# A change to a kernel

A Trainium2 kernel in Tile. Each change is traced through the code before it is run; then its result is given, and at the end why.

## The inputs

From the reference program:

~~~python
D_MODEL = 1024
BATCH = 1
SEQ = 1024
DEPTH = 1
CHUNK = 64
HEAD_DIM = 64
N_HEADS_A = 8
N_HEADS_B = 8
D_A = N_HEADS_A * HEAD_DIM
D_B = N_HEADS_B * HEAD_DIM
D_MIX = D_A + D_B
N_LEFT_CHUNKS = 8
BAND_CHUNKS = N_LEFT_CHUNKS + 1
REL_CLIP = 128
Q_BLOCK = 128
D_FF = 2816
CONV_WIDTH = 3
LN_EPS = 1e-5
DEEPNORM_ALPHA = (2.0 * DEPTH) ** 0.25
DEEPNORM_BETA = (8.0 * DEPTH) ** -0.25
PROJ_COLS = 3 * D_A + N_HEADS_A + 3 * D_B
SPLITS = (D_A, 2 * D_A, 3 * D_A, 3 * D_A + N_HEADS_A,
          3 * D_A + N_HEADS_A + D_B, 3 * D_A + N_HEADS_A + 2 * D_B)
GRID_W = 64
CTX_LEN = 256
N_MIXERS = 3
EPS = 1e-6
D_FF_2 = 4 * D_MODEL
N_DIRS = 2
GLA_HEADS = 4
GLA_DK = D_MODEL // 2
GLA_DV = D_MODEL
GLA_HK = GLA_DK // GLA_HEADS
GLA_HV = GLA_DV // GLA_HEADS
GLA_IN = 2 * GLA_DK + 2 * GLA_DV
GLA_GATE_RANK = 16
GLA_TAU = 16.0
GLA_CHUNK = 64
MLSTM_HEADS = 4
MLSTM_INNER = 2 * D_MODEL
MLSTM_HD = MLSTM_INNER // MLSTM_HEADS
MLSTM_QKV_BLOCK = 4
MLSTM_CONV = 4
MLSTM_CHUNK = 64
def setup_inputs(seed=0):
    out = dict(first_inputs(seed))
    for name, value in second_inputs(seed + 1).items():
        if name != "x":
            out[name + "_2"] = value
    return out
def setup_inputs(seed=0):
    import zlib
    import numpy as np
    out = dict(_drawn_inputs(seed))
    spreads = {}
    factors = {'rel_bias': 5.62,
     'conv_b': 5.966,
     'ctx_2': 3.249,
     'c_ctx_2': 5.108,
     'ada_b_2': 3.26,
     'norm1_g_2': 7.005,
     'norm2_g_2': 19.476,
     'gla_b_a_2': 5.903,
     'gla_g_head_2': 8.0,
     'final_g_2': 7.728}
    for name, (base, spread) in spreads.items():
        noise = np.random.default_rng([zlib.crc32(name.encode()), seed]).standard_normal(out[name].shape)
        drawn = base * np.exp(spread * noise) if base else spread * noise
        out[name] = jnp.asarray(drawn.astype(out[name].dtype))
    for name, factor in factors.items():
        out[name] = (out[name] * factor).astype(out[name].dtype)
    return out
~~~

## The kernel

This version passes the check below. Parts that the changes do not touch are left out, as marked.

~~~python
from collections import deque
from contextlib import ExitStack
import numpy as np
import concourse.bass as bass
import concourse.tile as tile
from concourse import mybir
from concourse.masks import make_identity
F32 = mybir.dt.float32
F32R = mybir.dt.float32r
BF16 = mybir.dt.bfloat16
AF = mybir.ActivationFunctionType
ALU = mybir.AluOpType
PSUM = bass.MemoryType.PSUM
P = 128
D = 1024
T = 1024
NT = T // P
KD = D // P
BIG = 3.0e38
LN_EPS = 1e-5
EPS = 1e-6
ALPHA = 2.0 ** 0.25
DFF = 2816
NCH = DFF // P
NMLP = 4096 // P
LAG = 2
CTXSHARE = 60000
CTXL = 256
HV = 256
QSC = 128.0 ** -0.5
TAU = 16.0
def drain(gen):
    for _ in gen:
        pass
def merge(gens):
    live = [[g, float(total), 0.0] for g, total in gens]
    while live:
        s = min(live, key=lambda e: e[2] / e[1])
        try:
            s[2] += next(s[0]) or 1.0
        except StopIteration:
            live.remove(s)
def build(tc, I, out, dbg=None, stop=None):
    nc = tc.nc
    PE, ACT, DVE, POOL, SP = nc.tensor, nc.scalar, nc.vector, nc.gpsimd, nc.sync
    ctx = ExitStack()
    def pool(stack, name, bufs, **kw):
        return stack.enter_context(tc.tile_pool(name=name, bufs=bufs, **kw))
# ... lines 49 to 52 left out
    banks = {}
    def set_banks(st, n, plan):
        banks.clear()
        for tag, (width, bufs, uses) in plan.items():
            pl = pool(st, f"ps{n}{tag}", bufs, space=PSUM)
            for u in uses.split():
                banks[u] = (pl, tag, 512 * width)
    def acc(use, n=512):
        pl, tag, width = banks[use]
        return pl.tile([P, width], F32, tag=tag, name=use)[:, 0:n]
    ident = const.tile([P, P], F32, name="ident")
    ones = const.tile([P, 1], F32, name="ones")
    mhalf = const.tile([P, 1], F32, name="mhalf")
    POOL.memset(mhalf, -0.5)
    hi = actp.tile([P, KD, T], F32R, name="act_hi")
    lo = actp.tile([P, KD, T], F32R, name="act_lo")
    def split(raw, h, l, scale=None):
        if scale is None:
            ACT.copy(h, raw)
            DVE.tensor_tensor(out=l, in0=raw, in1=h, op=ALU.subtract)
        else:
            ACT.activation(h, raw, AF.Identity, scale=scale)
            DVE.scalar_tensor_tensor(out=l, in0=raw, scalar=scale, in1=h, op0=ALU.mult, op1=ALU.subtract)
    def wlist(name):
        a = I[name]
        n = int(np.prod(a.shape[:-2]))
        if len(a.shape) == 4:
            a = a.rearrange("a b p n -> (a b) p n")
        return [a[i] for i in range(n)]
    def w_get(ap):
        n = ap.shape[-1]
        r = rawp.tile([P, n], F32, tag="raw", name="raw")
        SP.dma_start(out=r, in_=ap)
        h = wp.tile([P, n], F32R, tag="wh", name="wh")
        l = wp.tile([P, n], F32R, tag="wl", name="wl")
        split(r, h, l)
        return h, l
    def mm3(o, ah, al, bh, bl, first, last):
        PE.matmul(out=o, lhsT=ah, rhs=bh, start=first, stop=False)
        PE.matmul(out=o, lhsT=ah, rhs=bl, start=False, stop=False)
        PE.matmul(out=o, lhsT=al, rhs=bh, start=False, stop=last)
    vec = {n: const.tile([P, 8], F32, name=f"v_{n}") for n in ("gs1", "sh1", "gsc", "shc", "gs2", "sh2")}
    ng = const.tile([P, 2, 8], F32, name="ng")
    adab = const.tile([P, 6, 8], F32, name="adab")
    ghead = const.tile([P, 8], F32, name="ghead")
    cs = const.tile([P, 16], F32, name="cs")
    convc = const.tile([P, 2 * NCH, 4], F32, name="convc")
    SP.dma_start(out=convc, in_=I["conv"])
    SP.dma_start(out=ng, in_=I["norms"])
    SP.dma_start(out=adab, in_=I["ada_b_p"])
    SP.dma_start(out=ghead, in_=I["ghead"])
    SP.dma_start(out=cs, in_=I["cs"])
    m2d = tc.dram_tile([P, D], F32, name="m2d")
    m5d = tc.dram_tile([P, D], F32, name="m5d")
    def ada(v, c0, n, ar, ac):
        accs = [ac.tile([P, n], F32, tag="acc", name="ada_acc")]
        if v < 2:
            accs.append(ac.tile([P, n], F32, tag="acc2", name="ada_acc2"))
        for k in range(KD):
            w = ar.tile([P, n], F32, tag="w", name="ada_w")
            SP.dma_start(out=w, in_=I["ada_w"][2 * v + c0 // 512, k][:, c0 % 512:c0 % 512 + n])
            for i, a in enumerate(accs):
                s = cs[:, 8 * i + k:8 * i + k + 1]
                if k == 0:
                    DVE.tensor_scalar(out=a, in0=w, scalar1=s, scalar2=None, op0=ALU.mult)
                else:
                    DVE.scalar_tensor_tensor(out=a, in0=w, scalar=s, in1=a, op0=ALU.mult, op1=ALU.add)
            yield 1
        if v in (2, 5):
            psum = acc("ada", n)
            PE.matmul(out=psum, lhsT=ones.to_broadcast([P, P]), rhs=accs[0], start=True, stop=True)
            o = ac.tile([P, n], F32, tag="acc2", name="ada_o")
            cols = slice(c0, c0 + n)
            SP.dma_start(out=o, in_=I["ada_b"][v:v + 1, cols].to_broadcast([P, n]))
            DVE.tensor_tensor(out=o, in0=o, in1=psum, op=ALU.add)
            SP.dma_start(out=(m2d if v == 2 else m5d)[:, cols], in_=o)
        else:
            hs = slice(c0 // P, (c0 + n) // P)
            for i, a in enumerate(accs):
                psum = acc("ada", n // P)
                for j in range(n // P):
                    PE.matmul(out=psum[:, j:j + 1], lhsT=a[:, j * P:j * P + P], rhs=ones, start=True, stop=True)
                d = vec[{0: ("sh1", "shc"), 1: ("gs1", "gsc"), 3: ("sh2",), 4: ("gs2",)}[v][i]][:, hs]
                DVE.tensor_tensor(out=d, in0=psum, in1=adab[:, v, hs], op=ALU.add)
                if v in (1, 4):
                    DVE.scalar_tensor_tensor(out=d, in0=d, scalar=1.0, in1=ng[:, 0 if v == 1 else 1, hs], op0=ALU.add, op1=ALU.mult)
        yield 1
    ydram = [tc.dram_tile([P, T], F32, name=f"ydram{p}") for p in range(6)]
    def attention_phase():
        st = ExitStack()
        set_banks(st, "a", {"S": (1, 3, "S"), "tp": (1, 2, "ptp ada"), "mm": (1, 2, "proj"), "y": (1, 1, "y")})
        vp = pool(st, "vp", 1)
        qkp = pool(st, "qk", 2)
        pp = pool(st, "pp", 4)
        ptp = pool(st, "pt", 4)
        bp = pool(st, "bp", 2)
        yp = pool(st, "yp", 1)
        sm = pool(st, "sm", 4)
        f1 = pool(st, "f1", 1)
        ar = pool(st, "ar0", 2)
        Wqk, Wv = wlist("wqk"), wlist("wv")
        Wv0 = wlist("wv0")
        pair = {}
        V = [None] * NT
        def q_out(p, half, psum):
            X0, X1 = pair[p][:2]
            c = slice(half * 512, half * 512 + 512)
            a, b = slice(0, 64), slice(64, 128)
            ACT.activation(X0[a, c], psum[a], AF.Copy, scale=-0.125)
            ACT.activation(X1[b, c], psum[b], AF.Copy, scale=-0.125)
            DVE.scalar_tensor_tensor(out=X0[b, c], in0=psum[a], scalar=-0.125, in1=X0[a, c], op0=ALU.mult, op1=ALU.subtract)
            DVE.scalar_tensor_tensor(out=X1[a, c], in0=psum[b], scalar=-0.125, in1=X1[b, c], op0=ALU.mult, op1=ALU.subtract)
        def k_out(p, half, psum):
            Y0, Y1, Dk = pair[p][2:]
            c = slice(half * 512, half * 512 + 512)
            a, b = slice(0, 64), slice(64, 128)
            ACT.copy(Dk[:, c], psum)
            DVE.tensor_copy(out=Y0[b, c], in_=Dk[a, c])
            DVE.tensor_copy(out=Y1[a, c], in_=Dk[b, c])
            DVE.tensor_tensor(out=Y0[a, c], in0=psum[a], in1=Dk[a, c], op=ALU.subtract)
            DVE.tensor_tensor(out=Y1[b, c], in0=psum[b], in1=Dk[b, c], op=ALU.subtract)
        def alloc_pair(p):
            pair[p] = [qkp.tile([P, T], F32R, tag=n, name=n) for n in ("X0", "X1", "Y0", "Y1", "Dk")]
        def qk_proj(p):
            alloc_pair(p)
            for n, which in enumerate((q_out, k_out)):
                wh, wl = w_get(Wqk[2 * p + n])
                for half in range(2):
                    c = slice(half * 512, half * 512 + 512)
                    psum = acc("proj")
                    for k in range(KD):
                        kc = slice(k * P, k * P + P)
                        mm3(psum, wh[:, kc], wl[:, kc], hi[:, k, c], lo[:, k, c], k == 0, k == KD - 1)
                        if k % 2 == 1:
                            yield 1300
                    which(p, half, psum)
        zt = f1.tile([P, NT * 8], F32, name="zt")
        def v_proj(g):
            w2 = [w_get(Wv0[i] if g == 0 else Wv[2 * g - 2 + i]) for i in range(2)]
            n = 264 if g == 0 else 256
            for t in range(NT):
                tc_ = slice(t * P, t * P + P)
                psum = acc("proj", n)
                for k in range(KD):
                    wh, wl = w2[k // 4]
                    kc = slice((k % 4) * n, (k % 4) * n + n)
                    PE.matmul(out=psum, lhsT=hi[:, k, tc_], rhs=wh[:, kc], start=(k == 0), stop=False)
                    PE.matmul(out=psum, lhsT=hi[:, k, tc_], rhs=wl[:, kc], start=False, stop=False)
                    PE.matmul(out=psum, lhsT=lo[:, k, tc_], rhs=wh[:, kc], start=False, stop=(k == KD - 1))
                v = vp.tile([P, 4, 2, 64], F32R, tag=f"v{t}", name=f"v{t}")
                V[t] = v
                pv = psum[:, 0:256].rearrange("p (h d) -> p h d", h=4)
                ACT.copy(v[:, :, 0, :], pv)
                DVE.tensor_tensor(out=v[:, :, 1, :], in0=pv, in1=v[:, :, 0, :], op=ALU.subtract)
                if g == 0:
                    ACT.copy(zt[:, t * 8:t * 8 + 8], psum[:, 256:264])
                yield 2600
        alloc_pair(0)
        (qh, ql), (kh, kl) = w_get(Wqk[0]), w_get(Wqk[1])
        pq, pk = [acc("proj") for _ in range(2)], [acc("ptp") for _ in range(2)]
        for k in range(KD):
            r = pp.tile([P, T], F32, tag="P", name="xraw")
# ... lines 215 to 221 left out
        identb = f1.tile([P, P], BF16, name="identb")
        maskb = f1.tile([P, P], BF16, name="maskb")
        make_identity(nc, ident)
        DVE.tensor_copy(out=identb, in_=ident)
        POOL.memset(maskb, 0.0)
        POOL.affine_select(out=maskb, in_=maskb, pattern=[[-1, P]], compare_op=ALU.is_ge, fill=BIG, base=0, channel_multiplier=1)
        POOL.memset(ones, 1.0)
        sel8 = f1.tile([64, 8], F32R, name="sel8")
        selt = f1.tile([64, 8], F32, name="selt")
        DVE.tensor_copy(out=selt, in_=ident[0:64, 0:8])
        DVE.tensor_copy(out=selt[32:64], in_=ident[32:64, 32:40])
        DVE.tensor_copy(out=sel8, in_=selt)
        bf = f1.tile([8, 1], F32, name="bf")
        SP.dma_start(out=bf, in_=I["b_forget"])
# ... lines 236 to 238 left out
        cums = f1.tile([64, T], F32R, name="cums")
        def forget_sums():
            fa = pp.tile([P, T], F32, tag="P", name="fa")[0:8]
            fb = pp.tile([P, T], F32, tag="P", name="fb")[0:8]
            POOL.memset(cums.bitcast(F32), 0.0)
            for half in range(2):
                c = slice(half * 512, half * 512 + 512)
# ... lines 246 to 250 left out
                ACT.activation(fa[:, c], z8, AF.Abs, bias=bf)
                DVE.tensor_scalar(out=fb[:, c], in0=z8, scalar1=bf, scalar2=0.0, op0=ALU.add, op1=ALU.min)
            ACT.activation(fa, fa, AF.Exp, scale=-1.0)
            ACT.activation(fa, fa, AF.Ln, bias=1.0)
            DVE.tensor_tensor(out=fb, in0=fb, in1=fa, op=ALU.subtract)
            DVE.tensor_tensor_scan(out=fa, data0=ones[0:8].to_broadcast([8, T]), data1=fb, initial=0.0, op0=ALU.mult, op1=ALU.add)
            ACT.copy(cums[0:8], fa)
            DVE.tensor_tensor(out=cums[32:40], in0=fa, in1=cums[0:8], op=ALU.subtract)
        bias = {}
        def make_bias(h):
            bt = bp.tile([P, T], F32, tag="bias", name="bias")
            if h >= 8:
                for half in range(2):
                    c = slice(half * 512, half * 512 + 512)
                    psum = acc("S")
                    PE.matmul(out=psum, lhsT=sel8[:, h - 8:h - 7].to_broadcast([64, P]), rhs=cums[:, c], start=True, stop=True)
                    ACT.copy(bt[:, c], psum)
            else:
                SP.dma_start(out=bt[:, 0:640], in_=I["relb"][h])
                POOL.tensor_scalar(out=bt[:, 0:640], in0=bt[:, 0:640], scalar1=-1.0, scalar2=None, op0=ALU.mult)
                POOL.memset(bt[0:64, 576:640], BIG)
                POOL.memset(bt[64:128, 0:64], BIG)
            bias[h] = bt
        ytile = {}
        Pt = {}
        yacc = {}
        def keys(h, t):
            return 0 if h >= 8 else max(0, t - 4)
        def stage_qk(h, j, i):
            t = 2 * j + i
            X0, X1, Y0, Y1, Dk = pair[h // 2]
            X, Y = (X0, Y0) if h % 2 == 0 else (X1, Y1)
            rows = slice(0, 64) if h % 2 == 0 else slice(64, 128)
            k0 = keys(h, t)
            W = (t + 1 - k0) * P
            tq = slice(t * P, t * P + P)
            Pm = pp.tile([P, T], F32, tag="P", name="P")
            mx = sm.tile([P, 4], F32, tag="mx", name="mx")
            b0 = 0 if h >= 8 else 640 - W
            cuts = [0, W] if W <= 512 else [0, P * ((W // P + 1) // 2), W]
            for n, (c0, c1) in enumerate(zip(cuts, cuts[1:])):
                S = acc("S", c1 - c0)
                kc = slice(k0 * P + c0, k0 * P + c1)
                PE.matmul(out=S, lhsT=X[:, tq], rhs=Y[:, kc], start=True, stop=False)
                diag = h >= 8 and c1 == W
                PE.matmul(out=S, lhsT=X[rows, tq], rhs=Dk[rows, kc], start=False, stop=not diag)
                if diag:
                    PE.matmul(out=S[:, c1 - c0 - P:c1 - c0], lhsT=identb, rhs=maskb, start=False, stop=True)
                DVE.tensor_tensor_reduce(out=Pm[:, c0:c1], in0=S, in1=bias[h][:, b0 + c0:b0 + c1], scale=1.0,
                                         scalar=BIG if n == 0 else mx[:, 3:4], op0=ALU.add, op1=ALU.min,
                                         accum_out=mx[:, 0:1] if c1 == W else mx[:, 3:4])
            ACT.activation(Pm[:, 0:W], Pm[:, 0:W], AF.Exp, bias=mx[:, 0:1], scale=-1.0, accum_out=mx[:, 1:2])
            DVE.reciprocal(out=mx[:, 2:3], in_=mx[:, 1:2])
            POOL.tensor_scalar(out=Pm[:, 0:W], in0=Pm[:, 0:W], scalar1=mx[:, 2:3], scalar2=0.0, op0=ALU.mult, op1=ALU.add)
            Pt[h, t] = Pm
        def items(h, j):
            t0, t1 = 2 * j, 2 * j + 1
            a0, a1 = keys(h, t0), keys(h, t1)
            full = [kb for kb in range(min(a0, a1), t1 + 1) if a0 <= kb <= t0 and a1 <= kb <= t1]
            part = [(kb, 0) for kb in range(a0, t0 + 1) if kb not in full]
            part += [(kb, 1) for kb in range(a1, t1 + 1) if kb not in full]
            grans, cur, used = [], [], 0
            for kb, qs in [(kb, (0, 1)) for kb in full] + [(kb, (i,)) for kb, i in part]:
                n = P * len(qs)
                if used + n > 512:
                    grans.append((cur, used))
                    cur, used = [], 0
                cur.append((kb, qs, used))
                used += n
            grans.append((cur, used))
            return grans
        def stage_t(h, j, gran):
            cur, used = gran
            tp = acc("ptp")
            for kb, qs, off in cur:
                for n, i in enumerate(qs):
                    t = 2 * j + i
                    kk = (kb - keys(h, t)) * P
                    PE.transpose(out=tp[:, off + n * P:off + n * P + P], in_=Pt[h, t][:, kk:kk + P], identity=ident)
            ph = ptp.tile([P, 512], F32R, tag="ph", name="ph")
            pl = ptp.tile([P, 512], F32R, tag="pl", name="pl")
            ACT.copy(ph[:, 0:used], tp[:, 0:used])
            DVE.tensor_tensor(out=pl[:, 0:used], in0=tp[:, 0:used], in1=ph[:, 0:used], op=ALU.subtract)
            return ph, pl
        def stage_pv(h, j, gran, pt, first, last):
            if first:
                yacc[h, j] = acc("y", 256)
            yps = yacc[h, j]
            cur, used = gran
            for n, (kb, qs, off) in enumerate(cur):
                lhsT = V[kb][:, h % 4].rearrange("p a d -> p (a d)")
                w = P * len(qs)
                o = yps[:, qs[0] * P:qs[0] * P + w]
                for m, part in enumerate(pt):
                    PE.matmul(out=o, lhsT=lhsT, rhs=part[:, off:off + w], start=(first and n == 0 and m == 0),
                              stop=(last and n == len(cur) - 1 and m == 1))
        def stage_y(h, j):
            yps = yacc.pop((h, j))
            p = h // 2
            if p not in ytile:
                ytile[p] = yp.tile([P, T], F32, tag="y", name="y")
            tmp = sm.tile([64, 256], F32, tag="ytmp", name="ytmp", bufs=2)
            ACT.copy(tmp, yps[64:128])
            r = (h % 2) * 64
            DVE.tensor_tensor(out=ytile[p][r:r + 64, j * 256:j * 256 + 256], in0=yps[0:64], in1=tmp, op=ALU.add)
            if h % 2 == 1 and j == 3 and p < 6:
                SP.dma_start(out=ydram[p], in_=ytile[p])
        vdone = [0]
        feed = [iter(())]
        def need_v(n):
            while vdone[0] < n:
                next(feed[0])
        pend = deque()
        def pv_next():
            cur, g, pt, first, last = pend.popleft()
            need_v(8 * (cur[0] // 4) + 2 * cur[1] + 2)
            stage_pv(*cur, g, pt, first, last)
            if last:
                stage_y(*cur)
        def attn(pairs):
            units = [(h, j) for p in pairs for h in (2 * p, 2 * p + 1) for j in range(4)]
            for n in range(len(units) + 1):
                nxt = units[n] if n < len(units) else None
                cur = units[n - 1] if n else None
                grans = items(*cur) if cur else []
                if nxt:
                    if nxt[1] == 0:
                        make_bias(nxt[0])
                    stage_qk(nxt[0], nxt[1], 0)
                    yield 150 * (2 * nxt[1] + 1)
                for gi, g in enumerate(grans):
                    pt = stage_t(*cur, g)
                    pend.append((cur, g, pt, gi == 0, gi == len(grans) - 1))
                    if gi == 0 and nxt:
                        stage_qk(nxt[0], nxt[1], 1)
                    yield 450
                    if len(pend) > LAG:
                        pv_next()
                    yield 450
                if not cur and nxt:
                    stage_qk(nxt[0], nxt[1], 1)
            while pend:
                pv_next()
                yield 450
        def attn_cost(p):
            return sum(900 * len(items(h, j)) + 150 * (2 * j + 1) for h in (2 * p, 2 * p + 1) for j in range(4)) + 450 * LAG
        def projections(p):
            if p % 2 == 0:
                for c in v_proj(p // 2):
                    vdone[0] += 1
                    yield c
                if p == 0:
                    forget_sums()
            if p < 7:
                yield from qk_proj(p + 1)
        def modulation():
            ACT.activation(cs, cs, AF.Silu)
            for v in range(2):
                for c in range(0, D, 256):
                    yield from ada(v, c, 256, ar, f1)
        mod = modulation()
        def some(gen, n):
            for _ in range(n):
                try:
                    yield next(gen)
                except StopIteration:
                    return
        def split_y(p):
            if p < 6:
                y = pp.tile([P, T], F32, tag="P", name="yl")
                SP.dma_start(out=y, in_=ydram[p])
            else:
                y = ytile[p]
            kk = (p + 4) % 8
            split(y, hi[:, kk, :], lo[:, kk, :])
        for p in range(8):
            feed[0] = projections(p)
            merge([(some(mod, 13), 13), (attn([p]), attn_cost(p)), (feed[0], 20800 * ((p % 2 == 0) + (p < 7)) + 1)])
            if p == 6 and stop != "attn":
                split_y(6)
        if stop != "attn":
            for p in (0, 1, 2, 3, 4, 5, 7):
                split_y(p)
        return st, ytile
    st, ytile = attention_phase()
    if stop == "attn":
        for p in range(6):
            r = rawp.tile([P, T], F32, tag="raw", name="raw")
            SP.dma_start(out=r, in_=ydram[p])
            SP.dma_start(out=dbg["y"][(p + 4) % 8], in_=r)
        for p in (6, 7):
            SP.dma_start(out=dbg["y"][(p + 4) % 8], in_=ytile[p])
        st.close()
        ctx.close()
# ... lines 445 to 447 left out
    res = [resp.tile([P, D], F32, name=f"res{t}") for t in range(NT)]
# ... lines 449 to 452 left out
    def toks(t):
        return slice(t * P, t * P + P)
    def rstd_of(v, eps, scale=1.0):
        t = small.tile([P, 2], F32, tag="rstd", name="rstd")
        DVE.tensor_scalar(out=t[:, 0:1], in0=v, scalar1=scale, scalar2=eps, op0=ALU.mult, op1=ALU.add)
        POOL.tensor_tensor(out=t[:, 1:2], in0=t[:, 0:1], in1=mhalf, op=ALU.pow)
        return t[:, 1:2]
    def sums():
        return small.tile([P, 6], F32, tag="mv", name="mv")
    def layer_norm(r, mv, g, b, junk):
        DVE.tensor_scalar(out=mv[:, 2:3], in0=mv[:, 0:1], scalar1=mv[:, 1:2], scalar2=-1.0 / D, op0=ALU.add, op1=ALU.mult)
        ACT.activation(junk, r, AF.Square, bias=mv[:, 2:3], accum_out=mv[:, 3:4])
        rs = rstd_of(mv[:, 3:4], LN_EPS, 1.0 / D)
        POOL.tensor_scalar(out=r, in0=r, scalar1=mv[:, 2:3], scalar2=rs, op0=ALU.add, op1=ALU.mult)
        DVE.tensor_tensor(out=r, in0=r, in1=g, op=ALU.mult)
        DVE.tensor_tensor(out=r, in0=r, in1=b, op=ALU.add)
    def add_sum(o, a, b, s):
        DVE.tensor_tensor_reduce(out=o, in0=a, in1=b, scale=1.0, scalar=0.0, op0=ALU.add, op1=ALU.add, accum_out=s)
    def rms_of(r, junk, eps=EPS, n=D):
        ss = small.tile([P, 1], F32, tag="ss", name="ss")
        ACT.activation(junk, r, AF.Square, accum_out=ss)
        return rstd_of(ss, eps, 1.0 / n)
    def transposed(src, t, hi_t=None, lo_t=None, full=None, scale=None, shift=None, use="xtp"):
        hi_t = hi if hi_t is None else hi_t
        lo_t = lo if lo_t is None else lo_t
        for b in range(2):
            tp = acc(use)
            for j in range(4):
                k = 4 * b + j
                PE.transpose(out=tp[:, j * P:j * P + P], in_=src[:, k * P:k * P + P], identity=ident)
            o = tp.rearrange("p (k t) -> p k t", k=4)
            if full is not None:
                for j in range(4):
                    k = 4 * b + j
                    ACT.activation(full[:, k, :], tp[:, j * P:j * P + P], AF.Identity, bias=shift[:, k:k + 1], scale=scale[:, k:k + 1])
                o = full[:, 4 * b:4 * b + 4, :]
            h = hi_t[:, 4 * b:4 * b + 4, toks(t)]
            if full is None:
                ACT.copy(h, o)
            else:
                POOL.tensor_scalar(out=h, in0=o, scalar1=1.0, scalar2=0.0, op0=ALU.mult, op1=ALU.add)
            DVE.tensor_tensor(out=lo_t[:, 4 * b:4 * b + 4, toks(t)], in0=o, in1=h, op=ALU.subtract)
    def bcast(dst, name, row=0):
        a = I[name]
        SP.dma_start(out=dst, in_=a[row:row + 1, :].to_broadcast([P, D]))
    def square_product(wname, done, scale=None, st=None):
        wo = pool(st, "wo", 8)
        W = I[wname]
        for half in range(2):
            ws = []
            for k in range(KD):
                r = rawp.tile([P, 512], F32, tag="raw", name="raw")
                SP.dma_start(out=r, in_=W[k, half])
                h = wo.tile([P, 512], F32R, tag="h", name="woh")
                l = wo.tile([P, 512], F32R, tag="l", name="wol")
                split(r, h, l, None if scale is None else scale[:, k:k + 1])
                ws.append((h, l))
            for t in range(NT):
# ... lines 511 to 513 left out
                done(t, half, psum)
                yield 5200
    gc = gt = ge = gv = gs = gS = None
    a2s = ba = None
    Wg, Wgv, Wgr = wlist("g_qk"), wlist("g_v"), wlist("g_r")
    Wgv0 = wlist("g_v0")
    def gate_weights():
        nonlocal a2s, ba
        a2s = gc.tile([96, 2, 512], F32R, name="a2s")
        ba = gc.tile([P, 8], F32, name="ba")
        SP.dma_start(out=ba, in_=I["b_a"])
        r2 = rawp.tile([96, 2, 512], F32, tag="raw", name="a2raw")
        for i in range(3):
            SP.dma_start(out=r2[32 * i:32 * i + 32], in_=I["a2"])
        ACT.copy(a2s, r2)
        DVE.tensor_tensor(out=a2s[32:64], in0=r2[32:64], in1=a2s[32:64], op=ALU.subtract)
    def low_rank(hs, ht, c0, n):
        c = slice(c0, c0 + n)
        psum = acc("hps", n)[0:32]
        for t in range(n // P):
            PE.transpose(out=psum[:, toks(t)], in_=ht[c0 // P + t], identity=ident)
        ACT.copy(hs[0:32, c], psum)
        ACT.copy(hs[32:64, c], psum)
        DVE.tensor_tensor(out=hs[64:96, c], in0=psum, in1=hs[0:32, c], op=ALU.subtract)
    def gates(hs, h, c0, n, e, with_q):
# ... lines 539 to 541 left out
        for d in range(2):
# ... lines 543 to 545 left out
            t1 = gt.tile([P, n], F32, tag="t1", name="t1")
            t2 = gt.tile([P, n], F32, tag="t2", name="t2")
            ACT.activation(t1, z, AF.Abs, bias=b)
            ACT.activation(t1, t1, AF.Exp, scale=-1.0)
            DVE.tensor_scalar(out=t2, in0=z, scalar1=b, scalar2=0.0, op0=ALU.add, op1=ALU.min)
            t12.append((t1, t2))
        for t1, t2 in t12:
            ACT.activation(t1, t1, AF.Ln, bias=1.0)
        for d, (t1, t2) in enumerate(t12):
            DVE.tensor_tensor(out=t2, in0=t2, in1=t1, op=ALU.subtract)
            for t in range(m):
                DVE.tensor_tensor_scan(out=t1[:, toks(t)], data0=ones.to_broadcast([P, P]), data1=t2[:, toks(t)], initial=0.0, op0=ALU.mult, op1=ALU.add)
            t3 = t1.rearrange("p (t s) -> p t s", s=P)
            DVE.tensor_copy(out=e[d][:, 2, ts], in_=t3[:, :, 63])
# ... lines 560 to 564 left out
            if with_q:
                q = ge.tile([P, n], F32, tag="q", name="eq")
                ACT.activation(q, t1, AF.Exp, scale=1.0 / TAU)
                eq.append(q)
            k = ge.tile([P, n], F32, tag="k", name="ek")
# ... lines 570 to 572 left out
    def tile_factors(e, nt):
        for d in range(2):
            if d == 0:
                DVE.tensor_tensor(out=e[d][:, 2, 0:nt - 1], in0=e[d][:, 0, 1:nt], in1=e[d][:, 1, 0:nt - 1], op=ALU.mult)
            else:
                DVE.tensor_tensor(out=e[d][:, 2, 1:nt], in0=e[d][:, 0, 1:nt], in1=e[d][:, 1, 0:nt - 1], op=ALU.mult)
    def decays():
        return [gs.tile([P, 4, NT], F32, tag=f"e{d}", name="e") for d in range(2)]
    def feature_product(w, ah, al, N):
        wh, wl = w_get(w)
        for c0 in range(0, N, 512):
            c = slice(c0, min(N, c0 + 512))
            psum = acc("fp", c.stop - c0)
            for k in range(KD):
                kc = slice(k * P, k * P + P)
                mm3(psum, wh[:, kc], wl[:, kc], ah[:, k, c], al[:, k, c], k == 0, k == KD - 1)
            yield c0 // 512, psum
    def token_product(w2, ah, al, nt, n=HV):
        w2 = [w_get(w) for w in w2]
        for t in range(nt):
            psum = acc("tokp", n)
            for k in range(KD):
                wh, wl = w2[k // 4]
                kc = slice((k % 4) * n, (k % 4) * n + n)
                PE.matmul(out=psum, lhsT=ah[:, k, toks(t)], rhs=wh[:, kc], start=(k == 0), stop=False)
                PE.matmul(out=psum, lhsT=ah[:, k, toks(t)], rhs=wl[:, kc], start=False, stop=False)
                PE.matmul(out=psum, lhsT=al[:, k, toks(t)], rhs=wh[:, kc], start=False, stop=(k == KD - 1))
            yield t, psum
    def k_tokens(kt):
        tp = acc("ktp", P)
        PE.transpose(out=tp, in_=kt, identity=ident)
        k = gs.tile([P, P], F32, tag="ktok", name="ktok")
        ACT.copy(k, tp)
        return k
    def state_sum(kt, v):
        k = k_tokens(kt)
        psum = acc("dS", HV)
        PE.matmul(out=psum, lhsT=k, rhs=v, start=True, stop=True)
        return psum
    def order(d, nt):
        return list(range(nt)) if d == 0 else list(range(nt - 1, -1, -1))
    def context(st):
# ... lines 615 to 618 left out
        ch = gc.tile([P, KD, CTXL], F32R, name="ctx_h")
        cl = gc.tile([P, KD, CTXL], F32R, name="ctx_l")
        hs = gc.tile([96, CTXL], F32R, name="ctx_hs")
        for t in range(2):
# ... lines 623 to 626 left out
            transposed(x, t, ch, cl, f.rearrange("p (k t) -> p k t", k=KD), vec["gsc"], vec["shc"], use="ctp")
            yield 900
        ht = [gc.tile([P, 32], F32, name=f"ctx_ht{t}") for t in range(2)]
        for h in range(4):
            v = []
            def values():
                for t, psum in token_product(Wgv[2 * h:2 * h + 2] if h else Wgv0, ch, cl, 2, HV if h else HV + 32):
                    v.append(gv.tile([P, HV], F32, tag="v", name="vctx"))
                    ACT.copy(v[t], psum[:, 0:HV])
                    if h == 0:
                        ACT.copy(ht[t], psum[:, HV:HV + 32])
                    yield 2600
            if h == 0:
                yield from values()
                low_rank(hs, ht, 0, CTXL)
            e = decays()
            _, ek = gates(hs, h, 0, CTXL, e, False)
            tile_factors(e, 2)
            yield 300
            for _, psum in feature_product(Wg[2 * h + 1], ch, cl, CTXL):
                for d in range(2):
                    DVE.tensor_tensor(out=ek[d], in0=psum, in1=ek[d], op=ALU.mult)
                yield 2600
            if h:
                yield from values()
            for d in range(2):
                a, b = order(d, 2)
                s = gS.tile([P, HV], F32, tag="S", name="S0")
# ... lines 655 to 658 left out
                p1 = state_sum(ek[d][:, toks(b)], v[b])
                DVE.tensor_tensor(out=s, in0=p1, in1=s, op=ALU.add)
                DVE.tensor_scalar(out=s, in0=s, scalar1=fin, scalar2=None, op0=ALU.mult)
                SP.dma_start(out=s0d[2 * h + d], in_=s)
                yield 1100
    def mixed():
        st = ExitStack()
        set_banks(st, "m", {"sq": (1, 3, "sq"), "tp": (1, 2, "xtp"), "c": (1, 2, "z hps fp tokp"), "ct": (1, 1, "ctp ktp dS")})
        aux = pool(st, "aux", 1)
        aux2 = pool(st, "aux2", 2)
        g, b = aux.tile([P, D], F32, name="ln1g"), aux.tile([P, D], F32, name="ln1b")
        bcast(g, "ln1_g")
        bcast(b, "ln1_b")
        junk = aux.tile([P, D], BF16, name="junk")
        mv = {}
        def done(t, half, psum):
            c = slice(half * 512, half * 512 + 512)
            x = aux2.tile([P, 512], F32, tag="x", name="xres")
            SP.dma_start(out=x, in_=I["x"][toks(t), c])
            POOL.tensor_scalar(out=x, in0=x, scalar1=ALPHA, scalar2=0.0, op0=ALU.mult, op1=ALU.add)
            if half == 0:
                mv[t] = aux.tile([P, 6], F32, name=f"mv{t}")
            add_sum(res[t][:, c], psum, x, mv[t][:, half:half + 1])
            if half == 1:
                layer_norm(res[t], mv[t], g, b, junk)
                transposed(res[t], t)
        merge([(square_product("w_out", done, st=st), 83200), (context(st), CTXSHARE)])
        st.close()
    mixed()
    def dump_res(key):
        for t in range(NT):
            SP.dma_start(out=dbg[key][toks(t), :], in_=res[t])
        ctx.close()
    if stop == "x1":
        return dump_res("x1")
    def up(w, name):
        wh, wl = w_get(w)
        psum = acc("up", T)
        for half in range(2):
            c = slice(half * 512, half * 512 + 512)
            for k in range(KD):
                kc = slice(k * P, k * P + P)
                mm3(psum[:, c], wh[:, kc], wl[:, kc], hi[:, k, c], lo[:, k, c], k == 0, k == KD - 1)
        return psum
    def down(chs, g, wds, wdr, wdp, evac, tile_outer):
        def load(ch, half):
            r = wdr.tile([P, 512], F32, tag="r", name="wdraw")
            SP.dma_start(out=r, in_=wds[2 * ch + half])
            h = wdp.tile([P, 512], F32R, tag="h", name="wdh")
            l = wdp.tile([P, 512], F32R, tag="l", name="wdl")
            split(r, h, l)
            return h, l
        def one(t, half, ws):
            psum = acc("down")
            for n, ch in enumerate(chs):
                gh, gl = g[ch]
                mm3(psum, gh[:, toks(t)], gl[:, toks(t)], *ws[n], n == 0, n == len(chs) - 1)
            evac(t, half, psum)
        if tile_outer:
            ws = [[load(ch, half) for ch in chs] for half in range(2)]
            for t in range(NT):
                for half in range(2):
                    one(t, half, ws[half])
                yield t
        else:
            for half in range(2):
                ws = [load(ch, half) for ch in chs]
                for t in range(NT):
                    one(t, half, ws)
                yield half
    def ffn():
        st = ExitStack()
        set_banks(st, "f", {"mm": (1, 2, "down"), "tp": (1, 2, "xtp ada"), "big": (2, 2, "up tokp")})
        wdp = pool(st, "wdp", 6)
        ar = pool(st, "ar", 2)
        ac = pool(st, "ac", 1)
        gp = pool(st, "gp", 4)
        wdr = pool(st, "wdr", 2)
        cp = pool(st, "cp", 2)
        Wu, Wd = wlist("w_up"), wlist("w_down")
        groups = [list(range(i, min(i + 3, NCH))) for i in range(1, NCH, 3)]
        groups = [[0]] + groups
        def conv(psum, i, tag):
            o = cp.tile([P, T], F32, tag=tag, name="conv")
            c = convc[:, i, :]
            ACT.activation(o, psum, AF.Identity, scale=c[:, 2:3], bias=c[:, 3:4])
            DVE.scalar_tensor_tensor(out=o[:, 1:T], in0=psum[:, 0:T - 1], scalar=c[:, 1:2], in1=o[:, 1:T], op0=ALU.mult, op1=ALU.add)
            DVE.scalar_tensor_tensor(out=o[:, 2:T], in0=psum[:, 0:T - 2], scalar=c[:, 0:1], in1=o[:, 2:T], op0=ALU.mult, op1=ALU.add)
            return o
        def evac(n):
            def f(t, half, psum):
                r = res[t][:, half * 512:half * 512 + 512]
                if n == 0:
                    DVE.scalar_tensor_tensor(out=r, in0=r, scalar=ALPHA, in1=psum, op0=ALU.mult, op1=ALU.add)
                elif n < len(groups) - 1:
                    DVE.tensor_tensor(out=r, in0=r, in1=psum, op=ALU.add)
                else:
                    if half == 0:
                        mv[t] = sums()
                    add_sum(r, psum, r, mv[t][:, half:half + 1])
                    if half == 1:
                        norm2(t)
# ... lines 761 to 764 left out
        def norm2(t):
            if not gb:
                gb.extend(gp.tile([P, D], F32, tag=c, name=f"ln2{c}") for c in ("gh", "gl"))
                bcast(gb[0], "ln2_g")
                bcast(gb[1], "ln2_b")
                junk.append(wdr.tile([P, D], BF16, tag="r", name="junk"))
            layer_norm(res[t], mv[t], *gb, junk[0])
            if stop != "x2":
                SP.dma_start(out=x2d[t], in_=res[t])
        def norm1(t):
            xn = cp.tile([P, D], F32, tag="cg", name="xn")
            rs = rms_of(res[t], junk[0])
            POOL.tensor_scalar(out=xn, in0=res[t], scalar1=rs, scalar2=0.0, op0=ALU.mult, op1=ALU.add)
            full = cp.tile([P, KD, P], F32, tag="cv", name="full")
            transposed(xn, t, full=full, scale=vec["gs1"], shift=vec["sh1"])
        def first_values():
            for t, psum in token_product(Wgv0, hi, lo, NT, HV + 32):
                ACT.copy(v0[t], psum[:, 0:HV])
                ACT.copy(ht[t], psum[:, HV:HV + 32])
                yield
        def modulation():
            for v in range(2, 6):
                for c in range(0, D, 256):
                    yield from ada(v, c, 256, ar, ac)
        mod = modulation()
        def gated(ch):
            for _ in range(7):
                next(mod, None)
            cv = conv(up(Wu[2 * ch], "uv"), 2 * ch, "cv")
            cg = conv(up(Wu[2 * ch + 1], "ug"), 2 * ch + 1, "cg")
            ACT.activation(cg, cg, AF.Gelu_apprx_tanh)
            DVE.tensor_tensor(out=cv, in0=cv, in1=cg, op=ALU.mult)
            return cv
        def halved(cv):
            o = gp.tile([P, T], F32R, tag="gh", name="gh"), gp.tile([P, T], F32R, tag="gl", name="gl")
            split(cv, *o)
            return o
        prev = iter(())
        for n, chs in enumerate(groups):
            last = n == len(groups) - 1
            g = {ch: halved(gated(ch)) for ch in (chs[:1] if last else chs)}
            if last:
                wait = {ch: gated(ch) for ch in chs[1:]}
                drain(prev)
                g.update({ch: halved(cv) for ch, cv in wait.items()})
            prev = down(chs, g, Wd, wdr, wdp, evac(n), last)
            if not last:
# ... lines 812 to 835 left out
    mask2 = gc.tile([P, 2, P], F32, name="mask2")
    POOL.memset(mask2, 1.0)
    POOL.affine_select(out=mask2[:, 0, :], in_=mask2[:, 0, :], pattern=[[1, P]], compare_op=ALU.is_ge, fill=0.0, base=0, channel_multiplier=-1)
    POOL.affine_select(out=mask2[:, 1, :], in_=mask2[:, 1, :], pattern=[[-1, P]], compare_op=ALU.is_ge, fill=0.0, base=0, channel_multiplier=1)
    hs = gc.tile([96, T], F32R, name="hs")
    head = {}
    def prepare(h):
        G = [([], [], e) for e in decays()]
# ... lines 844 to 850 left out
        for i, psum in feature_product(Wg[2 * h], hi, lo, T):
# ... lines 852 to 854 left out
        for i, psum in feature_product(Wg[2 * h + 1], hi, lo, T):
# ... lines 856 to 859 left out
        for t, psum in token_product(Wgv[2 * h:2 * h + 2], hi, lo, NT) if h else ():
            v.append(gv.tile([P, HV], F32, tag="v", name="v"))
            ACT.copy(v[t], psum)
        head[h] = G, v
    def tile_of(parts, t):
        return parts[t // 4][:, toks(t % 4)]
    def scan(h):
        G, v = head.pop(h)
        S0 = []
        for d in range(2):
            s = gS.tile([P, HV], F32, tag="Sf" if d == 0 else "S", name="Sin", bufs=2 if d == 0 else None)
# ... lines 871 to 875 left out
        def step(d, t, s, tag):
            f = G[d][2][:, 2, t:t + 1]
            n = gS.tile([P, HV], F32, tag=tag, name="Snew", bufs=2 if d == 0 else None)
            ACT.activation(n, s, AF.Identity, scale=f)
            psum = state_sum(tile_of(G[d][1], t), v[t])
            DVE.scalar_tensor_tensor(out=n, in0=psum, scalar=f, in1=n, op0=ALU.mult, op1=ALU.add)
            return n
# ... lines 883 to 886 left out
        for t in range(NT):
# ... lines 888 to 890 left out
            am = gs.tile([P, 2, P], F32, tag="am", name="am")
            DVE.tensor_tensor(out=am, in0=att.rearrange("p (d t) -> p d t", d=2), in1=mask2, op=ALU.mult)
            asum = gs.tile([P, P], F32, tag="asum", name="asum")
# ... lines 894 to 900 left out
            ss = small.tile([P, 1], F32, tag="ss", name="oss")
# ... lines 902 to 905 left out
    def gate_out(h):
        for t, psum in token_product(Wgr[2 * h:2 * h + 2], hi, lo, NT):
            s = gs.tile([P, HV], F32, tag="sil", name="sil")
            ACT.activation(s, psum, AF.Silu)
            dst = res[t][:, h * HV:h * HV + HV]
            DVE.tensor_tensor(out=dst, in0=dst, in1=s, op=ALU.mult)
# ... lines 912 to 919 left out
    def o_projection():
        st = ExitStack()
# ... lines 922 to 926 left out
        m = aux.tile([P, D], F32, name="m2b")
        SP.dma_start(out=m, in_=m2d)
        def done(t, half, psum):
            c = slice(half * 512, half * 512 + 512)
            r = res[t]
            x = aux2.tile([P, 512], F32, tag="x", name="x2res")
# ... lines 933 to 935 left out
            if half == 1:
                SP.dma_start(out=hd[t], in_=r)
                xn = aux2.tile([P, D], F32, tag="xn", name="xn2")
                full = aux2.tile([P, KD, P], F32, tag="full", name="full2")
# ... lines 940 to 947 left out
    def mlp():
        st = ExitStack()
# ... lines 950 to 957 left out
        m5 = fc.tile([P, D], F32, name="m5b")
        SP.dma_start(out=m5, in_=m5d)
        fg = fc.tile([P, D], F32, name="fg")
        bcast(fg, "final_g")
        def evac(n):
            def f(t, half, psum):
# ... lines 964 to 969 left out
                if n == len(groups) - 1 and half == 1:
                    r = res[t]
                    h = rp.tile([P, D], F32, tag="r", name="hres")
# ... lines 973 to 979 left out
        for n, chs in enumerate(groups):
            g = {}
            for ch in chs:
                r = rp.tile([P, T], F32, tag="r", name="relu")
                ACT.activation(r, up(W1[ch], "u"), AF.Relu)
                ACT.activation(r, r, AF.Square)
                g[ch] = gp.tile([P, T], F32R, tag="gh", name="gh"), gp.tile([P, T], F32R, tag="gl", name="gl")
# ... lines 987 to 991 left out
def tiles_of(w, cols):
    a = w[:, cols]
    n = a.shape[1]
    return np.ascontiguousarray(a.reshape(KD, P, n).transpose(1, 0, 2).reshape(P, KD * n))
def halves(w, cols):
    a = w[:, cols]
    n = a.shape[1]
    return np.ascontiguousarray(a.reshape(2, 4, P, n).transpose(0, 2, 1, 3).reshape(2, P, 4 * n))
def by_part(v):
    return np.ascontiguousarray(v.reshape(8, P).T)
def cut(w):
    return np.ascontiguousarray(w.reshape(-1, P, 2, 512).transpose(0, 2, 1, 3))
# ... lines 1004 to 1052 left out
def kernel(**inputs):
# ... lines 1054 to 1058 left out
    for name, a in layout(inputs).items():
        a = np.ascontiguousarray(a)
        arrays[f"in_{name}"] = a
        aps[name] = nc.dram_tensor(f"in_{name}", a.shape, mybir.dt.from_np(a.dtype), kind="ExternalInput").ap()
    out = nc.dram_tensor("out_0", (T, D), F32, kind="ExternalOutput").ap()
# ... lines 1064 to 1068 left out
~~~

## The check

Each version is built for the chip and then run in the instruction-level simulator with its race detector on. The run must end, and the outputs must be finite and agree with the reference within bounds. A version can fail by a data race, a semaphore race, a deadlock, NaN or inf, wrong values, a read of memory that it has not written, or a refusal by the build. The simulator fills memory that was never written with NaN and refuses most reads of bytes that still belong to an earlier tile. Tile gives a tile its slot at its first write; tiles of one tag take their slots in the order in which the code first writes them, while other ready work may be reordered; a deadlock over slots is found when the kernel is built.

## Change 1, to the kernel above

~~~diff
--- before.py
+++ after.py
@@ -23,7 +23,8 @@
 DFF = 2816
 NCH = DFF // P
 NMLP = 4096 // P
-LAG = 2
+LAG = 1
+AHEAD = 3
 CTXSHARE = 60000
 CTXL = 256
 HV = 256
@@ -114,7 +115,11 @@
             for i, a in enumerate(accs):
                 s = cs[:, 8 * i + k:8 * i + k + 1]
                 if k == 0:
-                    DVE.tensor_scalar(out=a, in0=w, scalar1=s, scalar2=None, op0=ALU.mult)
+                    (POOL if v < 2 else DVE).tensor_scalar(out=a, in0=w, scalar1=s, scalar2=0.0, op0=ALU.mult, op1=ALU.add)
+                elif v < 2:
+                    x = ac.tile([P, n], F32, tag="prod", name="ada_prod", bufs=2)
+                    POOL.tensor_scalar(out=x, in0=w, scalar1=s, scalar2=0.0, op0=ALU.mult, op1=ALU.add)
+                    POOL.tensor_tensor(out=a, in0=a, in1=x, op=ALU.add)
                 else:
                     DVE.scalar_tensor_tensor(out=a, in0=w, scalar=s, in1=a, op0=ALU.mult, op1=ALU.add)
             yield 1
@@ -140,11 +145,11 @@
     ydram = [tc.dram_tile([P, T], F32, name=f"ydram{p}") for p in range(6)]
     def attention_phase():
         st = ExitStack()
-        set_banks(st, "a", {"S": (1, 3, "S"), "tp": (1, 2, "ptp ada"), "mm": (1, 2, "proj"), "y": (1, 1, "y")})
+        set_banks(st, "a", {"S": (1, 2, "S"), "tp": (1, 3, "ptp ada"), "mm": (1, 2, "proj"), "y": (1, 1, "y")})
         vp = pool(st, "vp", 1)
         qkp = pool(st, "qk", 2)
-        pp = pool(st, "pp", 4)
-        ptp = pool(st, "pt", 4)
+        pp = pool(st, "pp", 5)
+        ptp = pool(st, "pt", 3)
         bp = pool(st, "bp", 2)
         yp = pool(st, "yp", 1)
         sm = pool(st, "sm", 4)
@@ -167,8 +172,8 @@
             c = slice(half * 512, half * 512 + 512)
             a, b = slice(0, 64), slice(64, 128)
             ACT.copy(Dk[:, c], psum)
-            DVE.tensor_copy(out=Y0[b, c], in_=Dk[a, c])
-            DVE.tensor_copy(out=Y1[a, c], in_=Dk[b, c])
+            ACT.copy(Y0[b, c], psum[a])
+            ACT.copy(Y1[a, c], psum[b])
             DVE.tensor_tensor(out=Y0[a, c], in0=psum[a], in1=Dk[a, c], op=ALU.subtract)
             DVE.tensor_tensor(out=Y1[b, c], in0=psum[b], in1=Dk[b, c], op=ALU.subtract)
         def alloc_pair(p):
@@ -285,7 +290,7 @@
             W = (t + 1 - k0) * P
             tq = slice(t * P, t * P + P)
             Pm = pp.tile([P, T], F32, tag="P", name="P")
-            mx = sm.tile([P, 4], F32, tag="mx", name="mx")
+            mx = sm.tile([P, 4], F32, tag="mx", name="mx", bufs=8)
             b0 = 0 if h >= 8 else 640 - W
             cuts = [0, W] if W <= 512 else [0, P * ((W // P + 1) // 2), W]
             for n, (c0, c1) in enumerate(zip(cuts, cuts[1:])):
@@ -353,49 +358,65 @@
             ACT.copy(tmp, yps[64:128])
             r = (h % 2) * 64
             DVE.tensor_tensor(out=ytile[p][r:r + 64, j * 256:j * 256 + 256], in0=yps[0:64], in1=tmp, op=ALU.add)
-            if h % 2 == 1 and j == 3 and p < 6:
-                SP.dma_start(out=ydram[p], in_=ytile[p])
+            if h % 2 == 1 and j == 3:
+                if p < 6:
+                    SP.dma_start(out=ydram[p], in_=ytile[p])
+                elif p == 6 and stop != "attn":
+                    split_y(6)
         vdone = [0]
         feed = [iter(())]
         def need_v(n):
             while vdone[0] < n:
                 next(feed[0])
         pend = deque()
+        pvdone = [0]
         def pv_next():
             cur, g, pt, first, last = pend.popleft()
             need_v(8 * (cur[0] // 4) + 2 * cur[1] + 2)
             stage_pv(*cur, g, pt, first, last)
             if last:
                 stage_y(*cur)
-        def attn(pairs):
-            units = [(h, j) for p in pairs for h in (2 * p, 2 * p + 1) for j in range(4)]
-            for n in range(len(units) + 1):
-                nxt = units[n] if n < len(units) else None
-                cur = units[n - 1] if n else None
-                grans = items(*cur) if cur else []
-                if nxt:
-                    if nxt[1] == 0:
-                        make_bias(nxt[0])
-                    stage_qk(nxt[0], nxt[1], 0)
-                    yield 150 * (2 * nxt[1] + 1)
+                pvdone[0] += 1
+        units = [(h, j) for h in range(16) for j in range(4)]
+        issued = [0]
+        def ahead(n):
+            while issued[0] < min(n, 2 * len(units)):
+                (h, j), i = units[issued[0] // 2], issued[0] % 2
+                if i == 0 and j == 0:
+                    if h % 2 == 0 and h:
+                        yield -1
+                    make_bias(h)
+                stage_qk(h, j, i)
+                issued[0] += 1
+                yield 75 * (2 * j + 1)
+        def attn():
+            for n, cur in enumerate(units):
+                yield from ahead(2 * n + AHEAD + 1)
+                grans = items(*cur)
                 for gi, g in enumerate(grans):
                     pt = stage_t(*cur, g)
                     pend.append((cur, g, pt, gi == 0, gi == len(grans) - 1))
-                    if gi == 0 and nxt:
-                        stage_qk(nxt[0], nxt[1], 1)
+                    if gi == 0:
+                        yield from ahead(2 * n + AHEAD + 2)
                     yield 450
                     if len(pend) > LAG:
                         pv_next()
                     yield 450
-                if not cur and nxt:
-                    stage_qk(nxt[0], nxt[1], 1)
             while pend:
                 pv_next()
                 yield 450
         def attn_cost(p):
             return sum(900 * len(items(h, j)) + 150 * (2 * j + 1) for h in (2 * p, 2 * p + 1) for j in range(4)) + 450 * LAG
+        stream = attn()
+        def until_pair():
+            for c in stream:
+                if c < 0:
+                    return
+                yield c
         def projections(p):
             if p % 2 == 0:
+                while pvdone[0] < 8 * p:
+                    yield 300
                 for c in v_proj(p // 2):
                     vdone[0] += 1
                     yield c
@@ -425,9 +446,7 @@
             split(y, hi[:, kk, :], lo[:, kk, :])
         for p in range(8):
             feed[0] = projections(p)
-            merge([(some(mod, 13), 13), (attn([p]), attn_cost(p)), (feed[0], 20800 * ((p % 2 == 0) + (p < 7)) + 1)])
-            if p == 6 and stop != "attn":
-                split_y(6)
+            merge([(some(mod, 13), 13), (until_pair(), attn_cost(p)), (feed[0], 20801 * ((p % 2 == 0) + (p < 7)) + 1)])
         if stop != "attn":
             for p in (0, 1, 2, 3, 4, 5, 7):
                 split_y(p)
~~~

### Trace

**Step 1. The diff in order.**
- Constants: `LAG` 2→1, new `AHEAD = 3`.
- `ada`, v < 2: the sums move from DVE to POOL, with a new tag `prod` (2 slots). For v ≥ 2 only the k == 0 form changes.
- `set_banks`: S 3→2 banks, tp 2→3.
- Pools: `pp` 4→5, `pt` 4→3.
- `k_out`: two partition-shifting copies move to ACT and read `psum`.
- `mx`: 8 slots.
- `stage_y`: calls `split_y(6)`; the call after the merge goes.
- `pv_next`: counts `pvdone`.
- `attn`: becomes one stream over 64 units, with `ahead`, a `-1` marker and `until_pair`.
- `projections`: even p waits on `pvdone`.
- The merge line takes `until_pair()` and 20801.

**Step 2. `ada` on POOL.** `w`, `cs`, `x` and `a` are all SBUF F32, so POOL touches no PSUM. The operand form (column scalar, then `scalar2=0.0, op1=ALU.add`) is the one `Pm` already uses on POOL. For k = 0 each accumulator is written whole; for k = 1..7 `x` is written whole before `tensor_tensor(out=a, in0=a, in1=x)`. Up to two accumulators each take a `prod` tile whose only reader is the next line, so two slots suffice. The Trainium skill's GPSIMD page asks for a wait where a POOL instruction reads partitions that a different core wrote in the preceding one; here partitions match, and these are tile dependencies, which Tile's semaphores cover. The added `+ 0.0` changes no value for v ≥ 2.

**Step 3. PSUM.** 2+3+2+1 = 8 banks, which is what the Trainium skill's PSUM page gives per partition. At the start `pq` takes both proj banks and `pk` two of three tp banks. `stage_qk` with W = 1024 has cuts 0, 512, 1024: two S tiles, each read by its reduce before the next use of that slot. Two banks therefore cost overlap only.

**Step 4. `k_out`.** `ACT.copy(Y0[b, c], psum[a])` reads PSUM partitions 0–63 and writes SBUF 64–127. Is the shift legal on ACT? `ACT.copy(tmp, yps[64:128])` shifts the other way, and here too the starts are 0 and 64. Is the value still the high part matching `Dk`? `ACT.copy(Dk[:, c], psum)` rounds the same PSUM value to F32R on the same engine, so Y0[b] equals Dk[a]. The low parts still subtract `Dk` on equal partitions. All four quarters of Y0 and Y1 are still written.

**Step 5. The stream's trips.** n = 0: `ahead(4)` issues tiles 0–3 (units 0 and 1); after granule 0, `ahead(5)` issues tile 4. n = 1: `ahead(6)` issues tile 5, and after granule 0 tile 6. So `stage_t` of unit n always finds tiles 2n and 2n+1 in `Pt`. n = 6: after granule 0, tile 16 belongs to h = 2, j = 0, so `-1` is yielded before `make_bias(2)`. `until_pair` returns; a `for` loop does not close `stream`, which a name holds. Merge 0 then finishes `projections(0)`, hence `qk_proj(1)`, before the stream resumes and reads `pair[1]`. n = 63: `min(n, 2 * len(units))` stops at 128, and `while pend` drains.

**Step 6. P slots.** Most tiles live in code order: 2n to 2n+4, five, against `pp` 5. Tile 2n+5 comes at unit n+1, after every transpose of unit n. What of `fa` and `fb`, written amid the stream in merge 0? They are tiles six and seven at worst, and must wait for 2n and 2n+1, whose remaining transposes come later in code. Those transposes need tp, `ph`/`pl` and later V; V for group 0 is complete, since `forget_sums` follows all eight `v_proj` trips. None of them needs a P tile later than `fb`, and Tile may reorder ready work past the waiting write. `stage_qk` for tile 2n+4 may hold S banks behind `fb`, but transposes use tp. Lines 246 to 250, which make `z8`, are left out; nothing is inferred from them. No cycle shows in the printed lines.

**Step 7. `pt` and `LAG`.** Before `stage_t`, `pend` holds at most one granule; the new one makes two, then `pv_next` pops. Three slots hold two. The y bank is opened at `first` and closed at `last` in FIFO order, so one bank is enough.

**Step 8. `pvdone` and V.** The increment is indented under `if last`, so it counts units; pairs before p hold 8p units. Could V be overwritten early? In merge 2, units 13, 14 and 15 still have PV work; `while pvdone[0] < 8 * p` keeps `v_proj(1)` back until 16, after unit 15's PV is written. Could it spin for ever? `need_v` loops on `next(feed[0])`. Units 13, 14 and 15 need at most 8, and `vdone` is 8, so no spin. Unit 16 needs 10; FIFO order has by then made `pvdone` 16, so `next` reaches `v_proj`. The call comes from the stream, never from inside the feed, so the generator is not re-entered. The largest need is 8·3+8 = 32, reached in merge 6.

**Step 9. QK and bias slots.** `alloc_pair(p + 1)` in merge p reuses pair p−1's slots. At the marker every `stage_qk` of pair p−1 is already written, so the release needs nothing later. `bias` has two slots, and `make_bias(h)` follows all of h−1's QK reads. `mx` is used only inside its own `stage_qk`.

**Step 10. `split_y(6)`.** It overwrites `hi[:, 2, :]` and `lo`, which hold x for the projections. Unit 55 (h = 13, j = 3) gets its last PV in merge 7, since the marker for pair 7 comes in unit 54. By then `projections(6)`, with `v_proj(3)` and `qk_proj(7)`, is drained, and `projections(7)` makes no product. No reader of x comes after it in code, and earlier reads are ordered by Tile. It reads `ytile[6]` before `ytile[7]` takes the single y slot, takes no P tile, and is bound before the loop runs. The final list omits 6, so it is split once.

**Step 11. Space.** `pp` adds 4 KiB, `pt` gives back 4 KiB (two tags of 2 KiB), `prod` adds 2 KiB, `mx` little. Lines 49 to 52, with the sizes of `rawp` and `wp`, are left out, so the total cannot be formed; the growth is small.

**Step 12. Weighing.** No fault follows from the printed lines. The riskiest new access is `v_proj` overwriting V while the previous pair's last PV is pending; `while pvdone[0] < 8 * p` closes it. Next is the early `split_y(6)`, closed by merge 6 draining its feed. What remains is SBUF space and the unseen `z8` lines. The forecast is that the version passes.

Verdict before the run: it passes the check (chance of passing: 83 in 100).

### Result

The version passed the check.

## Why change 1 passed

A near version read memory that it had not written, or went out of bounds:

~~~text
RuntimeError: Attempt to read data for sbuf tensor y_5375 (id: 859) accessed memory that's potentially conflicting with
  - y_4729 (line 356, 
~~~

From that version to this one:

~~~diff
--- before.py
+++ after.py
@@ -359,6 +359,9 @@
             r = (h % 2) * 64
             DVE.tensor_tensor(out=ytile[p][r:r + 64, j * 256:j * 256 + 256], in0=yps[0:64], in1=tmp, op=ALU.add)
-            if h % 2 == 1 and j == 3 and p < 6:
-                SP.dma_start(out=ydram[p], in_=ytile[p])
+            if h % 2 == 1 and j == 3:
+                if p < 6:
+                    SP.dma_start(out=ydram[p], in_=ytile[p])
+                elif p == 6 and stop != "attn":
+                    split_y(6)
         vdone = [0]
         feed = [iter(())]
@@ -445,6 +448,4 @@
             feed[0] = projections(p)
             merge([(some(mod, 13), 13), (until_pair(), attn_cost(p)), (feed[0], 20801 * ((p % 2 == 0) + (p < 7)) + 1)])
-            if p == 6 and stop != "attn":
-                split_y(6)
         if stop != "attn":
             for p in (0, 1, 2, 3, 4, 5, 7):
~~~

The easiest place to break is the moment `split_y(6)` reads `ytile[6]`. The stream now runs ahead: tile 112 opens pair 7 and is reached after granule 0 of unit 54, since `ahead(2 * n + AHEAD + 2)` is then `ahead(113)`. There `yield -1` makes `until_pair` return, so merge 6 can end while units 53, 54 and 55 (h = 13, j = 1, 2 and 3) still owe their `stage_y` writes, as with `LAG = 1` the last granule of unit 53 is still in `pend`: rows 64 to 127, columns 256 to 1023 of `ytile[6]`.

The near version called `split_y(6)` right after that merge. The read would cover those unwritten columns of the single `y` slot, which an earlier y tile had used. Its message, a read of `y_5375` "potentially conflicting with" `y_4729`, fits that exactly; that the two are `ytile[6]` and an earlier pair's tile is likely, as the message does not name pairs.

The passing version calls it inside `stage_y` under `if h % 2 == 1 and j == 3`, just after the last `DVE.tensor_tensor` into `ytile[p]`. In the kernel before the change, `attn([p])` drained `pend` within merge 6, which protected the old place. The deciding rule, read only bytes already written under that tile, comes from the check and the message.

The trace in hindsight. The forecast was right. Step 10 decided it: it places unit 55's last PV in merge 7 "since the marker for pair 7 comes in unit 54", and shows that merge 6 has drained every projection that reads x from `hi` and `lo`. Step 12 ranked `v_proj` over V as riskiest, with `split_y(6)` next; the near run failed at the latter. Steps 6 and 11 rested partly on left-out lines (`z8`, pool sizes); the pass settles that the build found space and no slot deadlock. Step 8's worry, V overwritten before the last PV of the earlier group, is also closed by the run for this order, in the simulator only; the chip is not run.

To carry over. When a loop's work is turned into a stream that crosses its old boundary, recheck each call that stood after that boundary: find the unit whose write completes the tile it reads, and whether that write is still pending there.
